# Reordering the projection filler jobs: the short-conv triples move up beside the pool jobs, and the last q/k/v projections go to the end

A Trainium2 kernel in Tile, reviewed for correctness before it was run.

## The reference

~~~python
import math
import jax, jax.numpy as jnp
from jax import lax
import numpy as np
D_MODEL = 1024
BATCH = 1
SEQ = 1024
DEPTH = 1
ATTN_WIDTH = D_MODEL // 2
ATTN_HEAD_DIM = 64
ATTN_QK_DIM = ATTN_HEAD_DIM // 2
ATTN_HEADS = ATTN_WIDTH // ATTN_HEAD_DIM
POOL_WIDTH = D_MODEL // 4
POOL_WINDOWS = (2, 4, 8, 16)
POOL_GROUPS = len(POOL_WINDOWS)
POOL_GROUP_DIM = POOL_WIDTH // POOL_GROUPS
CONV_WIDTH = D_MODEL // 4
CONV_GROUPS = 4
CONV_K = 3
MIX_WIDTH = ATTN_WIDTH + POOL_WIDTH + CONV_WIDTH
IN_WIDTH = 3 * ATTN_WIDTH + POOL_WIDTH + 3 * CONV_WIDTH
D_FF = ((8 * D_MODEL // 3 + 255) // 256) * 256
Q_BLOCK = 128
EPS = 1e-6
kernel_name = "hymba_style_diffattn_pool_shortconv_encoder"
def rmsnorm(x, g):
    xf = x.astype(jnp.float32)
    y = xf * lax.rsqrt(jnp.mean(xf * xf, axis=-1, keepdims=True) + EPS)
    return (y * g.astype(jnp.float32)).astype(x.dtype)
def alibi_slopes(n_heads):
    return jnp.asarray(np.array([2.0 ** (-8.0 * (h + 1) / n_heads) for h in range(n_heads)], dtype=np.float32))
def diff_attention(q, k, v, lam, slopes):
    b_, s_ = q.shape[0], q.shape[1]
    nblk = s_ // Q_BLOCK
    scale = ATTN_QK_DIM ** -0.5
    qb = q.reshape(b_, nblk, Q_BLOCK, ATTN_HEADS, 2, ATTN_QK_DIM).transpose(1, 0, 2, 3, 4, 5)
    kpos = jnp.arange(s_)
    def one_block(args):
        qi, blk = args
        qpos = blk * Q_BLOCK + jnp.arange(Q_BLOCK)
        dist = jnp.abs(qpos[:, None] - kpos[None, :]).astype(jnp.float32)
        bias = -slopes[:, None, None] * dist[None]
        s = jnp.einsum('bqhpd,bkhpd->bphqk', qi, k).astype(jnp.float32) * scale + bias
        p = jax.nn.softmax(s, axis=-1)
        w = p[:, 0] - lam * p[:, 1]
        return jnp.einsum('bhqk,bkhd->bqhd', w.astype(v.dtype), v)
    out = lax.map(one_block, (qb, jnp.arange(nblk)))
    return out.transpose(1, 0, 2, 3, 4).reshape(b_, s_, ATTN_HEADS, ATTN_HEAD_DIM)
def multiscale_pool(u, w_pool, pool_scale):
    b_, s_, _ = u.shape
    uf = u.astype(jnp.float32)
    csum = jnp.concatenate([jnp.zeros((b_, 1, POOL_WIDTH), jnp.float32), jnp.cumsum(uf, axis=1)], axis=1)
    t = jnp.arange(s_)
    pooled = []
    for g, w in enumerate(POOL_WINDOWS):
        cg = csum[..., g * POOL_GROUP_DIM:(g + 1) * POOL_GROUP_DIM]
        lo = jnp.clip(t - w // 2, 0, s_)
        hi = jnp.clip(t + w - w // 2, 0, s_)
        total = jnp.take(cg, hi, axis=1) - jnp.take(cg, lo, axis=1)
        cnt = (hi - lo).astype(jnp.float32)
        pooled.append(total / cnt[None, :, None])
    pooled = jnp.stack(pooled, axis=2)
    diff = pooled - uf.reshape(b_, s_, POOL_GROUPS, POOL_GROUP_DIM)
    mixed = jnp.einsum('bsgc,gcd->bsgd', diff, w_pool.astype(jnp.float32))
    return (mixed.reshape(b_, s_, POOL_WIDTH) * pool_scale.astype(jnp.float32)).astype(u.dtype)
def short_gated_conv(b_gate, c_gate, xh, conv_w):
    u = c_gate * xh
    up = jnp.pad(u, ((0, 0), (1, 1), (0, 0)))
    y = conv_w[0] * up[:, :-2] + conv_w[1] * up[:, 1:-1] + conv_w[2] * up[:, 2:]
    return b_gate * y
def modulate(h, shift, scale):
    return h * (1.0 + scale[:, None, :]) + shift[:, None, :]
def setup_inputs(seed: int = 0) -> dict:
    key = jax.random.key(seed)
    ks = jax.random.split(key, 20)
    f32 = jnp.float32
    n = lambda k, shape, s: jax.random.normal(k, shape, f32) * s
    return {
        "x": n(ks[0], (BATCH, SEQ, D_MODEL), 1.0),
        "c": n(ks[1], (BATCH, D_MODEL), 1.0),
        "w_ada": n(ks[2], (DEPTH, D_MODEL, 6 * D_MODEL), D_MODEL ** -0.5),
        "b_ada": n(ks[3], (DEPTH, 6 * D_MODEL), 0.02),
        "g_mix": 1.0 + n(ks[4], (DEPTH, D_MODEL), 0.1),
        "w_in": n(ks[5], (DEPTH, D_MODEL, IN_WIDTH), D_MODEL ** -0.5),
        "lambda_q1": n(ks[6], (DEPTH, ATTN_QK_DIM), 0.1),
        "lambda_k1": n(ks[7], (DEPTH, ATTN_QK_DIM), 0.1),
        "lambda_q2": n(ks[8], (DEPTH, ATTN_QK_DIM), 0.1),
        "lambda_k2": n(ks[9], (DEPTH, ATTN_QK_DIM), 0.1),
        "g_subln": 1.0 + n(ks[10], (DEPTH, ATTN_WIDTH), 0.1),
        "w_pool": n(ks[11], (DEPTH, POOL_GROUPS, POOL_GROUP_DIM, POOL_GROUP_DIM), POOL_GROUP_DIM ** -0.5),
        "pool_scale": 1.0 + n(ks[12], (DEPTH, POOL_WIDTH), 0.1),
        "conv_w": n(ks[13], (DEPTH, CONV_K, CONV_WIDTH), 0.5),
        "w_out": n(ks[14], (DEPTH, MIX_WIDTH, D_MODEL), MIX_WIDTH ** -0.5),
        "g_ffn": 1.0 + n(ks[15], (DEPTH, D_MODEL), 0.1),
        "w_gate_up": n(ks[16], (DEPTH, D_MODEL, 2 * D_FF), D_MODEL ** -0.5),
        "w_down": n(ks[17], (DEPTH, D_FF, D_MODEL), D_FF ** -0.5),
        "g_final": 1.0 + n(ks[18], (D_MODEL,), 0.1),
    }
def reference(x, c, w_ada, b_ada, g_mix, w_in, lambda_q1, lambda_k1, lambda_q2, lambda_k2,
              g_subln, w_pool, pool_scale, conv_w, w_out, g_ffn, w_gate_up, w_down, g_final):
    b_, s_, _ = x.shape
    slopes = alibi_slopes(ATTN_HEADS)
    c_act = jax.nn.silu(c)
    o_q, o_k, o_v = ATTN_WIDTH, 2 * ATTN_WIDTH, 3 * ATTN_WIDTH
    o_p = o_v + POOL_WIDTH
    o_b, o_c = o_p + CONV_WIDTH, o_p + 2 * CONV_WIDTH
    for l in range(DEPTH):
        mod = c_act @ w_ada[l] + b_ada[l]
        sh1, sc1, gt1, sh2, sc2, gt2 = jnp.split(mod, 6, axis=-1)
        h = modulate(rmsnorm(x, g_mix[l]), sh1, sc1)
        proj = h @ w_in[l]
        q = proj[..., :o_q].reshape(b_, s_, ATTN_HEADS, 2, ATTN_QK_DIM)
        k = proj[..., o_q:o_k].reshape(b_, s_, ATTN_HEADS, 2, ATTN_QK_DIM)
        v = proj[..., o_k:o_v].reshape(b_, s_, ATTN_HEADS, ATTN_HEAD_DIM)
        u_pool = proj[..., o_v:o_p]
        b_gate, c_gate, x_conv = proj[..., o_p:o_b], proj[..., o_b:o_c], proj[..., o_c:]
        lambda_init = 0.8 - 0.6 * math.exp(-0.3 * l)
        lam = (jnp.exp(jnp.sum(lambda_q1[l].astype(jnp.float32) * lambda_k1[l].astype(jnp.float32)))
               - jnp.exp(jnp.sum(lambda_q2[l].astype(jnp.float32) * lambda_k2[l].astype(jnp.float32)))
               + lambda_init)
        attn = diff_attention(q, k, v, lam, slopes)
        attn = rmsnorm(attn, g_subln[l].reshape(ATTN_HEADS, ATTN_HEAD_DIM)) * (1.0 - lambda_init)
        y_a = attn.reshape(b_, s_, ATTN_WIDTH)
        y_b = multiscale_pool(u_pool, w_pool[l], pool_scale[l])
        y_c = short_gated_conv(b_gate, c_gate, x_conv, conv_w[l])
        mixed = jnp.concatenate([y_a, y_b, y_c], axis=-1) @ w_out[l]
        x = x + gt1[:, None, :] * mixed
        h = modulate(rmsnorm(x, g_ffn[l]), sh2, sc2)
        gate, up = jnp.split(h @ w_gate_up[l], 2, axis=-1)
        x = x + gt2[:, None, :] * ((jax.nn.silu(gate) * up) @ w_down[l])
    return rmsnorm(x, g_final)
_drawn_inputs = setup_inputs
def setup_inputs(seed=0):
    import zlib
    import numpy as np
    out = dict(_drawn_inputs(seed))
    spreads = {}
    factors = {'lambda_q1': 8.0, 'lambda_k1': 8.0, 'lambda_q2': 6.15, 'lambda_k2': 8.0}
    for name, (base, spread) in spreads.items():
        noise = np.random.default_rng([zlib.crc32(name.encode()), seed]).standard_normal(out[name].shape)
        drawn = base * np.exp(spread * noise) if base else spread * noise
        out[name] = __import__('jax').numpy.asarray(drawn.astype(out[name].dtype))
    for name, factor in factors.items():
        out[name] = (out[name] * factor).astype(out[name].dtype)
    return out
~~~

## The kernel before

This version deadlocked:

~~~text
DeadlockException: Deadlock detected!
Tile stq_3170 (needed by I-3171, InstDMACopy from kernel.py::279) is waiting for a slot of tag 'stq' (without tag= or offset=, a tile's tag is its name) of pool 'ap' (bufs=2); all of that tag's slots are held by stq_1946, stq_2585.
Tile stk_3175 (needed by I-3176, InstDMACopy from kernel.py::279) is waiting for a slot of tag 'stk' (without tag= or offset=, a tile's tag is its name) of pool 'ap' (bufs=2); all of that tag's slots are held by stk_1951, stk_2590.
Tile cU_4074 (needed by I-4075, InstMemset from kernel.py::353) is waiting for a slot of tag 'pU' of pool 'sp' (bufs=1); all of that tag's slots are held by cU_3433.
Tile whi_3444 (needed by I-3446, InstTensorCopy from kernel.py::135) is waiting for a slot of tag 'hi' of pool 'wst' (bufs=2); all of that tag's slots are held by whi_3009, whi_3205.
Tile raw_3853 (needed by I-3854, InstDMACopy from kernel.py::130) is waiting for a slot of tag 'raw' (without tag= or offset=, a tile's tag is its name) of pool 'wst' (bufs=2); all of that tag's slots are held by raw_3442, raw_3686.
Tile wada2_3226 (needed by I-3227, InstDMACopy from kernel.py::398) is waiting for a slot of tag 'wad' of pool 'sp' (bufs=1); all of that tag's slots are held by wada2_3021.
Tile ptv_3051 (needed by I-3052, InstMatmult from kernel.py::297) is waiting for a slot of tag 'mm' of pool 'psM' (bufs=2); all of that tag's slots are held by pp0_3023, ptv_3045.
[cut]
~~~

Parts that the change does not touch are left out, as marked.

~~~python
from collections import deque
from contextlib import ExitStack
import concourse.bass as bass
import concourse.tile as tile
from concourse import mybir
from concourse._compat import with_exitstack
F32 = mybir.dt.float32
F32R = mybir.dt.float32r
I32 = mybir.dt.int32
BF16 = mybir.dt.bfloat16
AF = mybir.ActivationFunctionType
ALU = mybir.AluOpType
AX = mybir.AxisListType
PSUM = bass.MemoryType.PSUM
DRAM = bass.MemoryType.DRAM
P = 128
S = 1024
D = 1024
NK = D // P
NH = 8
DQ = 32
DV = 64
DFF = 2816
NF = DFF // P
EPS = 1e-6
LAMBDA_INIT = 0.8 - 0.6
QSCALE = DQ ** -0.5
WINDOWS = (2, 4, 8, 16)
NB = 24
PRIO_START, PRIO_SCORE, PRIO_TAIL, PRIO_LOAD, PRIO_DONE = 50, 70, 75, 0, 0
PRE_STEPS, FILL_END = 14, 66
MM_US, AV_US, GEMV_US = 0.232, 3.8, 1.3
# ... lines 33 to 39 left out
):
# ... lines 41 to 45 left out
    const = ctx.enter_context(tc.tile_pool(name="const", bufs=1))
    dram = ctx.enter_context(tc.tile_pool(name="dram", bufs=1, space=DRAM))
    wst = ctx.enter_context(tc.tile_pool(name="wst", bufs=2))
    small = ctx.enter_context(tc.tile_pool(name="small", bufs=4))
    qk_dram = {(a, j): dram.tile([2, P, S], F32R, name=f"{a}_dram{j}") for a in "qk" for j in range(4)}
    x1_dram = dram.tile([8, P, D], F32, name="x1_dram")
    gt_dram = dram.tile([2, D], F32, name="gt_dram")
    t_dram = dram.tile([3, P, 4, S // 2], F32, name="t_dram")
    a_dram = dram.tile([7, NF // 2, P, S // 2], F32, name="a_dram")
    y_dram = dram.tile([NK, P, S], F32, name="y_dram")
    est = ExitStack()
    early = est.enter_context(tc.tile_pool(name="early", bufs=1))
    ist = ExitStack()
    init = ist.enter_context(tc.tile_pool(name="init", bufs=1))
    NV = 84
    vcol = const.tile([P, NV], F32, name="vcol")
    nc.sync.dma_start(vcol, vecs)
    tab = const.tile([P, P + 34], F32, name="tab")
# ... lines 64 to 66 left out
    ones = const.tile([P, 1], F32, name="ones")
    nc.vector.memset(ones, 1.0)
    cz = early.tile([P, 8, 32], F32, name="cz")
    nc.vector.memset(cz, 0.0)
    cact = init.tile([P, 8], F32, name="cact")
    nc.scalar.activation(cact, vcol[:, 76:84], AF.Silu)
    nc.vector.tensor_copy(cz[:, :, 0], cact)
    modc = const.tile([P, 48], F32, name="modc")
    amul = const.tile([P, 2, NK], F32, name="amul")
    gs8 = early.tile([P, 4], F32, name="gs8")
    neglam = early.tile([P, 1], F32, name="neglam")
    psM = ctx.enter_context(tc.tile_pool(name="psM", bufs=2, space=PSUM))
    psS = est.enter_context(tc.tile_pool(name="psS", bufs=2, space=PSUM))
    psT = est.enter_context(tc.tile_pool(name="psT", bufs=2, space=PSUM))
    hst = ExitStack()
    hpool = hst.enter_context(tc.tile_pool(name="hpool", bufs=1, side="right"))
    hh = [hpool.tile([P, S], F32R, tag=f"hh{k}", name=f"hh{k}") for k in range(NK)]
    hl = [hpool.tile([P, S], F32R, tag=f"hl{k}", name=f"hl{k}") for k in range(NK)]
    def inv_sqrt(dst, v, eng):
        n = v.shape[1]
        i = small.tile([P, 8], I32, tag="ni", name="ni")[:, :n]
        t = small.tile([P, 8], F32, tag="nt", name="nt")[:, :n]
# ... lines 89 to 99 left out
    RS = float(2 ** 26)
    def inv_rms(dst, s, b):
        w = small.tile([P, 4], F32, tag="nw", name="nw")
# ... lines 103 to 117 left out
    def row_cols(pc, rows):
        for i in range(4):
            nc.tensor.transpose(pc[:, i * P:(i + 1) * P], rows[:, i * P:(i + 1) * P], ident)
        cols = small.tile([P, 4], F32, tag="cols", name="cols")
# ... lines 122 to 124 left out
    def mod_cols(rows, n, pool, tag):
        cols = row_cols(pool.tile([P, 512], F32, tag=tag, name="pc"), rows)
        nc.vector.tensor_tensor(modc[:, 4 * n:4 * n + 4], cols, vcol[:, 4 * n:4 * n + 4], op=ALU.add)
    def prep(src, hi_eng, lo_eng, pool=wst, bufs=2):
        raw = pool.tile([P, NK, P], F32, tag="raw", name="raw", bufs=bufs)
        nc.sync.dma_start(raw, src)
        hi = pool.tile([P, NK, P], F32R, tag="hi", name="whi", bufs=bufs)
        lo = pool.tile([P, NK, P], F32R, tag="lo", name="wlo", bufs=bufs)
# ... lines 133 to 139 left out
    pq = psS.tile([P, S], F32, tag="S", name="pq")
    pk = psS.tile([P, S], F32, tag="S", name="pk")
    with ExitStack() as st:
        sx = st.enter_context(tc.tile_pool(name="sx", bufs=1))
        sw = st.enter_context(tc.tile_pool(name="sw", bufs=2))
        xt, wad = [], {}
        def load_x(u):
            for t in range(4 * u, 4 * u + 4, 2):
                a = sw.tile([P, 2, D], F32, tag="wada", name="x2", bufs=9)
                for i in range(2):
                    nc.sync.dma_start(a[:, i], x[(t + i) * P:(t + i + 1) * P, :])
                    xt.append(a[:, i])
        def load_ada(q):
            for n in (q, 4 + q):
                wad[n] = sw.tile([P, 8, 256], F32, tag="wada", name="wada", bufs=9)
# ... lines 155 to 158 left out
        load_ada(0)
        w0.append(prep(w_in[4], nc.scalar, nc.vector))
        for q in range(1, 4):
            load_ada(q)
        lamv = init.tile([P, 4, DQ], F32, name="lamv")
        nc.sync.dma_start(lamv.rearrange("p a b -> p (a b)"), lams4.to_broadcast([P, 4 * DQ]))
        nc.vector.tensor_scalar(gs8, vcol[:, 64:68], 1.0 - LAMBDA_INIT, None, op0=ALU.mult)
        ss = sx.tile([P, 8], F32, name="ss")
        rs = sx.tile([P, 8], F32, name="rs")
        rs2 = sx.tile([P, 8], F32, name="rs2")
        xT = sx.tile([P, NK, S], F32, name="xT")
        sqd = sx.tile([P, S], F32, name="sqd")
# ... lines 171 to 176 left out
        def x_tile(t):
            nc.vector.tensor_scalar(xt[t], xt[t], rs2[:, t:t + 1], None, op0=ALU.mult)
            for g, (pool, tag) in enumerate(((psM, "mm"), (psT, "pt"))):
                pt = pool.tile([P, 512], F32, tag=tag, name="ptx")
# ... lines 181 to 189 left out
        def gemv(q):
            pgs[q] = pt = psT.tile([P, 512], F32, tag="pt", name="pg")
# ... lines 192 to 196 left out
        def mod_fin(q):
            rows = sw.tile([P, 512], F32, tag="rows", name="rows", bufs=1)
            nc.scalar.copy(rows, pgs[q])
            cols = row_cols(psT.tile([P, 512], F32, tag="pt", name="pc"), rows)
# ... lines 201 to 232 left out
        lamp = init.tile([P, 2, DQ], F32, name="lamp")
        nc.vector.tensor_tensor(lamp[:, 0, :], lamv[:, 0, :], lamv[:, 1, :], op=ALU.mult)
        nc.vector.tensor_tensor(lamp[:, 1, :], lamv[:, 2, :], lamv[:, 3, :], op=ALU.mult)
        lams = init.tile([P, 2], F32, name="lams")
        nc.vector.tensor_reduce(lams, lamp, axis=AX.X, op=ALU.add)
        lame = init.tile([P, 2], F32, name="lame")
# ... lines 239 to 242 left out
    ap = est.enter_context(tc.tile_pool(name="ap", bufs=1))
    diag = ap.tile([P, NH, P], BF16, name="diag")
    ident_bf = ap.tile([P, P], BF16, name="ident_bf")
# ... lines 246 to 248 left out
    sp_ = sst.enter_context(tc.tile_pool(name="sp", bufs=1, side="right"))
    def proj_steps(w, done):
        hi, lo = w
        pp = []
        for half in range(2):
            pp.append(psM.tile([P, 512], F32, tag="mm", name=f"pp{half}"))
# ... lines 255 to 263 left out
    def spill(pair, which, parts, scale):
        th = sp_.tile([P, S], F32R, tag="pU", name="qkh", bufs=1)
        tl = sp_.tile([P, S], F32R, tag="pA", name="qkl", bufs=1)
# ... lines 267 to 274 left out
    def load_stack(h, which):
        tt = ap.tile([P, 2, S], F32R, tag="st" + which, name="st" + which, bufs=2)
# ... lines 277 to 285 left out
    def vdone(pair):
        def fn(pp):
            vT = sp_.tile([P, S], F32, tag="pB", name="vT", bufs=1)
            for u in range(2):
                nc.scalar.copy(vT[:, u * 512:(u + 1) * 512], pp[u])
            def late():
                vn = ap.tile([P, NK, P], F32, tag="vn", name="vn", bufs=2)
                for u in range(2):
                    pt = psM.tile([P, 512], F32, tag="mm", name="ptv")
# ... lines 295 to 303 left out
    def pooldone(ci):
        def fn(pp):
            W = 1040
            U = sp_.tile([P, W], F32, tag="pU", name="pU", bufs=1)
            A = sp_.tile([P, W], F32, tag="pA", name="pA", bufs=1)
            B = sp_.tile([P, W], F32, tag="pB", name="pB", bufs=1)
# ... lines 310 to 314 left out
            g.tensor_tensor(A[:, 1:1039], U[:, 0:1038], U[:, 1:1039], op=ALU.add)
            if ci == 0:
                g.tensor_tensor(B[64:P, 2:1038], A[64:P, 1:1037], A[64:P, 3:1039], op=ALU.add)
            else:
# ... lines 319 to 321 left out
            for pr, T in ((slice(0, 64), A), (slice(64, P), B)):
                for e0, c0 in ((8, 1), (1024, 9)):
                    g.tensor_tensor(T[pr, e0:e0 + 8], T[pr, e0:e0 + 8], cnt[pr, ci, c0:c0 + 8], op=ALU.mult)
                    g.tensor_tensor(U[pr, e0:e0 + 8], T[pr, e0:e0 + 8], U[pr, e0:e0 + 8], op=ALU.subtract)
                nc.vector.scalar_tensor_tensor(U[pr, 16:1024], T[pr, 16:1024], cnt[pr, ci, 0:1], U[pr, 16:1024],
                                       op0=ALU.mult, op1=ALU.subtract)
            wp = sp_.tile([P, P], F32, tag="wp", name="wp", bufs=1)
            nc.gpsimd.memset(wp, 0.0)
            nc.sync.dma_start(wp[0:64, 0:64], w_pool[2 * ci])
            nc.sync.dma_start(wp[64:P, 64:P], w_pool[2 * ci + 1])
            def late():
                for u in range(2):
                    pt = psM.tile([P, 512], F32, tag="mm", name="ptp")
                    nc.tensor.matmul(pt, wp, U[:, 8 + u * 512:8 + (u + 1) * 512], start=True, stop=True)
                    ys = ap.tile([P, 512], F32, tag="ysf", name="ys", bufs=1)
                    nc.scalar.activation(ys, pt, AF.Copy, scale=vcol[:, 68 + ci:69 + ci])
                    ystore(4 + ci, ys, u * 512, 512)
            late.at = 13
            return late
        return fn
    cv = {}
    def conv_c(ci):
        def fn(pp):
            cs = sp_.tile([P, S], F32, tag="pA", name="cs", bufs=1)
            for u in range(2):
                nc.scalar.copy(cs[:, u * 512:(u + 1) * 512], pp[u])
            cv["c"] = cs
        return fn
    def conv_x(ci):
        def fn(pp):
            U = sp_.tile([P, 1026], F32, tag="pU", name="cU", bufs=1)
            nc.gpsimd.memset(U[:, 0:1], 0.0)
            nc.gpsimd.memset(U[:, 1025:1026], 0.0)
            for u in range(2):
                nc.vector.tensor_tensor(U[:, 1 + u * 512:1 + (u + 1) * 512], pp[u],
                                        cv["c"][:, u * 512:(u + 1) * 512], op=ALU.mult)
            t = sp_.tile([P, S], F32, tag="pB", name="ct", bufs=1)
            w = lambda i: vcol[:, 70 + 2 * i + ci:71 + 2 * i + ci]
            nc.scalar.activation(t, U[:, 0:1024], AF.Copy, scale=w(0))
            nc.vector.scalar_tensor_tensor(t, U[:, 1:1025], w(1), t, op0=ALU.mult, op1=ALU.add)
            nc.vector.scalar_tensor_tensor(t, U[:, 2:1026], w(2), t, op0=ALU.mult, op1=ALU.add)
            cv["t"] = t
        return fn
    def conv_b(ci):
        def fn(pp):
            for u in range(2):
                ys = ap.tile([P, 512], F32, tag="ysf", name="ysc", bufs=1)
                nc.vector.tensor_tensor(ys, pp[u], cv["t"][:, u * 512:(u + 1) * 512], op=ALU.mult)
                ystore(6 + ci, ys, u * 512, 512)
        return fn
    ada_rows = {}
    def ada_steps(n, u, wt):
        pt = psM.tile([P, 512], F32, tag="mm", name="pga")
        for j in range(4):
            q = 32 * j
            nc.tensor.matmul(pt[q:q + 32, :], cz[:, 4 * u + j, :], wt[:, j, :],
                             start=True, stop=True, tile_position=(0, q))
        yield GEMV_US
        if u == 0:
            ada_rows[n] = sp_.tile([P, 512], F32, tag="rows", name="rows2", bufs=1)
            nc.scalar.copy(ada_rows[n], pt)
            return None
        rows = ada_rows[n]
        nc.vector.tensor_tensor(rows, rows, pt, op=ALU.add)
        def late():
            if 6 <= n < 10:
                mod_cols(rows, n, psM, "mm")
            else:
                pb = psM.tile([P, 512], F32, tag="mm", name="pb")
                nc.tensor.matmul(pb[0:1, :], ones, rows, start=True, stop=True)
                r1 = ap.tile([P, 512], F32, tag="ysf", name="row1", bufs=1)
                nc.scalar.copy(r1[0:1, :], pb[0:1, :])
                nc.sync.dma_start(gt_dram[n // 6:n // 6 + 1, (n % 2) * 512:(n % 2) * 512 + 512], r1[0:1, :])
        return late
    def ada_load(n, u):
        wt = sp_.tile([P, 4, 512], F32, tag="wad", name="wada2", bufs=1)
        nc.sync.dma_start(wt, w_ada2[n - 4, u])
        return wt
    yn, ctxs = {}, {}
    def qk(u, p):
        h, qb = u // 8, u % 8
        if qb % 4 == 0 and p == 0:
            ctxs[u // 4] = {"zt": small.tile([P, 2, 4], F32, tag="zt", name="zt"), "dt": []}
        zt = ctxs[u // 4]["zt"]
        slot = qb % 4
        Q, K = stacks[("q", h)], stacks[("k", h)]
        qs = slice(qb * P, (qb + 1) * P)
        sp = psS.tile([P, S], F32, tag="S", name="sp")
        for half in range(2):
            nc.tensor.matmul(sp[:, half * 512:(half + 1) * 512], Q[:96 + NB, p, qs],
                             K[:96 + NB, p, half * 512:(half + 1) * 512],
                             start=True, stop=(half != qb // 4))
        nc.tensor.matmul(sp[:, qs], ident_bf, diag[:, h, :], start=False, stop=True)
        nm = small.tile([P, 1], F32, tag="nm", name="nm")
        nc.vector.tensor_reduce(nm, sp, axis=AX.X, op=ALU.max, negate=True)
        e = ap.tile([P, S], F32, tag="E", name="E", bufs=5)
        nc.scalar.activation(e, sp, AF.Exp, bias=nm, accum_out=zt[:, p, slot:slot + 1])
        ctxs[u // 4].setdefault(slot, []).append(e)
    def combine_e(u):
        cx = ctxs[u // 4]
        slot = u % 4
        zt, E = cx["zt"], cx[slot]
        r = small.tile([P, 1], F32, tag="r", name="r")
        nc.vector.reciprocal(r, zt[:, 1, slot:slot + 1])
        nr = small.tile([P, 1], F32, tag="nr", name="nr")
        nc.vector.scalar_tensor_tensor(nr, zt[:, 0, slot:slot + 1], neglam, r, op0=ALU.mult, op1=ALU.mult)
        nc.vector.scalar_tensor_tensor(E[0], E[1], nr, E[0], op0=ALU.mult, op1=ALU.add)
    def transpose_e(u, g):
        cx = ctxs[u // 4]
        slot = u % 4
        E = cx[slot]
        if slot % 2 == 0 and g == 0:
            cx["dt"].append(ap.tile([P, NK, 256], F32, tag="dt", name="dt", bufs=2))
        dt = cx["dt"][-1]
        pt = psT.tile([P, 512], F32, tag="pt", name="ptd")
        for t in range(4):
            kc = 4 * g + t
            nc.tensor.transpose(pt[:, t * P:(t + 1) * P], E[0][:, kc * P:(kc + 1) * P], ident)
        nc.scalar.copy(dt[:, 4 * g:4 * g + 4, (slot % 2) * P:(slot % 2 + 1) * P],
                       pt.rearrange("p (a b) -> p a b", b=P))
    def tail_av(w):
        h = w // 2
        cx = ctxs[w]
        vn = vnat[h // 2]
        c0 = (h % 2) * DV
        po = psT.tile([P, 512], F32, tag="pt", name="po")
        for kc in range(NK):
            for sub in range(2):
                nc.tensor.matmul(po[sub * 64:sub * 64 + 64, :256], vn[:, kc, c0:c0 + DV],
                                 cx["dt"][sub][:, kc, :], start=(kc == 0), stop=(kc == NK - 1),
                                 tile_position=(0, sub * 64))
        oT = ap.tile([P, 256], F32, tag="oT", name="oT", bufs=2)
        nc.scalar.copy(oT, po[:, :256])
        cx["oT"] = oT
    def tail_norm(w):
        h = w // 2
        cx = ctxs[w]
        zt, oT = cx["zt"], cx["oT"]
        pn = psT.tile([P, 512], F32, tag="pt", name="pn")
        for j in range(2):
            nc.tensor.transpose(pn[:, j * P:(j + 1) * P], oT[:, j * P:(j + 1) * P], ident)
        o4 = ap.tile([P, 4, DV], F32, tag="o4", name="o4", bufs=2)
        nc.scalar.copy(o4.rearrange("p (s j) d -> p s j d", s=2),
                       pn[:, :256].rearrange("p (j s d) -> p s j d", j=2, s=2))
        sq = ap.tile([P, 4, DV], F32, tag="sq", name="sq", bufs=1)
        nc.vector.tensor_tensor(sq, o4, o4, op=ALU.mult)
        ms = small.tile([P, 4], F32, tag="ms", name="ms")
        nc.vector.tensor_reduce(ms, sq, axis=AX.X, op=ALU.add)
        z2 = small.tile([P, 4], F32, tag="z2", name="z2")
        nc.vector.scalar_tensor_tensor(z2, zt[:, 0, :], EPS, zt[:, 0, :], op0=ALU.mult, op1=ALU.mult)
        vv = small.tile([P, 4], F32, tag="vv", name="vv")
        nc.vector.scalar_tensor_tensor(vv, ms, 1.0 / DV, z2, op0=ALU.mult, op1=ALU.add)
        rr = small.tile([P, 4], F32, tag="rr", name="rr")
        inv_sqrt(rr, vv, nc.vector)
        key = (h // 2, w % 2)
        if key not in yn:
            yn[key] = ap.tile([P, 4, P], F32, tag="yn", name="yn", bufs=2)
        c0 = (h % 2) * DV
        nc.vector.tensor_tensor(yn[key][:, :, c0:c0 + DV], o4,
                                rr.unsqueeze(2).to_broadcast([P, 4, DV]), op=ALU.mult)
    def tail_y(w):
        h = w // 2
        if h % 2 == 0:
            return
        pair, win = h // 2, w % 2
        yt = yn[(pair, win)]
        py = psT.tile([P, 512], F32, tag="pt", name="py")
        for b in range(4):
            nc.tensor.transpose(py[:, b * P:(b + 1) * P], yt[:, b, :], ident)
        ys = ap.tile([P, 512], F32, tag="ysa", name="ysa", bufs=1)
        nc.scalar.activation(ys, py, AF.Copy, scale=gs8[:, pair:pair + 1])
        ystore(pair, ys, win * 512, 512)
    def job(fc, done):
        def load():
            with tc.high_priority(PRIO_LOAD):
                return prep(w_in[fc], nc.scalar, nc.vector)
        def fin(pp):
            with tc.high_priority(PRIO_DONE):
                return done(pp)
        return load, (lambda w: proj_steps(w, fin))
    def ada_job(n, u):
        return (lambda: ada_load(n, u)), (lambda w: ada_steps(n, u, w))
    def gate_bc(r, gt):
        n = 2 + 3 * r
        m = wst.tile([P, D], F32, tag="lo", name="m_bc")
        nc.sync.dma_start(gt, b_ada[0:1, n * D:(n + 1) * D].to_broadcast([P, D]))
        nc.sync.dma_start(m, gt_dram[r:r + 1, :].to_broadcast([P, D]))
        nc.vector.tensor_tensor(gt, gt, m, op=ALU.add)
        return gt
    jobs = [job(8, vdone(0))]
    for j in range(1, 4):
        jobs.append(job(j, lambda pp, j=j: spill(j, "q", pp, QSCALE)))
        jobs.append(job(4 + j, lambda pp, j=j: spill(j, "k", pp, 1.0)))
        if j < 3:
            jobs.append(job(11 + j, pooldone(j - 1)))
        jobs.append(job(8 + j, vdone(j)))
    for ci in range(2):
        jobs.append(job(16 + ci, conv_c(ci)))
        jobs.append(job(18 + ci, conv_x(ci)))
        jobs.append(job(14 + ci, conv_b(ci)))
    n_proj = len(jobs)
    halves = [ada_job(n, u) for n in range(4, 12) for u in range(2)]
    first = n_proj - len(halves)
    jobs = deque(y for i, x in enumerate(jobs) for y in ([x] if i < first else [x, halves[i - first]]))
    woh, wol, wor = {}, {}, {}
    K_EARLY, K_LATE = (4, 5, 6, 7, 0, 1, 2), 3
    gates = {}
    def wo_raw(k):
        raw = wor[k] = wst.tile([P, D], F32, tag=("raw", "hi", "lo", "raw")[len(wor) % 4], name="wor")
        nc.sync.dma_start(raw, w_out[k * P:(k + 1) * P, :])
        nc.vector.tensor_tensor(raw, raw, gates[0], op=ALU.mult)
    def wo_split(k):
        if k not in wor:
            wo_raw(k)
        woh[k] = hpool.tile([P, D], F32R, tag=f"hh{k}", name=f"woh{k}")
        wol[k] = hpool.tile([P, D], F32R, tag=f"hl{k}", name=f"wol{k}")
        nc.scalar.copy(woh[k], wor[k])
        nc.vector.tensor_tensor(wol[k], wor[k], f(woh[k]), op=ALU.subtract)
    po_ = {}
    def switch_load():
        gates[0] = gate_bc(0, sp_.tile([P, 1040], F32, tag="pU", name="gt1", bufs=1)[:, :D])
        for k in K_EARLY[:3]:
            wo_raw(k)
    def switch_steps(_):
        while state["late"]:
            state["late"].popleft()[1]()
        for k in K_EARLY + (K_LATE,):
            wo_split(k)
        sst.close()
        po_["A"] = hst.enter_context(tc.tile_pool(name="opA", bufs=1, side="right"))
        po_["x"] = [po_["A"].tile([P, 512], F32, tag="xt", name="xt", bufs=3)]
        y_load(0)
        yield 0.0
    yops = {}
    def y_load(t):
        if t in yops or t > 7:
            return
        pool, ts_ = po_["A"], slice(t * P, (t + 1) * P)
        yr = pool.tile([P, 7, P], F32, tag="yr", name="yr")
        nc.sync.dma_start(yr[:, 0:4], y_dram[4:8, :, ts_].rearrange("k p n -> p k n"))
        nc.sync.dma_start(yr[:, 4:7], y_dram[0:3, :, ts_].rearrange("k p n -> p k n"))
        yh = pool.tile([P, 7, P], F32R, tag="yh", name="yh", bufs=2)
        yl = pool.tile([P, 7, P], F32R, tag="yl", name="yl", bufs=2)
        nc.scalar.copy(yh, yr)
        nc.vector.tensor_tensor(yl, yr, f(yh), op=ALU.subtract)
        yops[t] = yh, yl
    def out_early(t):
        def gen(_):
            y_load(t)
            yh, yl = yops[t]
            for u in range(2):
                us = slice(u * 512, (u + 1) * 512)
                xt = po_["x"].pop() if po_["x"] else po_["A"].tile([P, 512], F32, tag="xt", name="xt", bufs=3)
                nc.sync.dma_start(xt, x[t * P:(t + 1) * P, us])
                po = psM.tile([P, 512], F32, tag="mm", name="po")
                for j, k in enumerate(K_EARLY):
                    for i, (a, b) in enumerate(((yh, woh), (yl, woh), (yh, wol))):
                        nc.tensor.matmul(po, a[:, j, :], b[k][:, us], start=(j == 0 and i == 0),
                                         stop=(j == 6 and i == 2))
                    if j in (1, 3, 5):
                        if u == 0 and j == 3:
                            y_load(t + 1)
                        yield 6 * MM_US
                nc.vector.tensor_tensor(xt, xt, po, op=ALU.add)
                nc.sync.dma_start(x1_dram[t, :, us], xt)
                yield 3 * MM_US
        return (lambda: None), gen
    jobs.append((switch_load, switch_steps))
    jobs.extend(out_early(t) for t in range(8))
    x1t = {}
    def x1_rows(g, tiles):
        pool, cs = po_["A"], slice(g * 512, (g + 1) * 512)
        yr = pool.tile([P, 4, P], F32, tag="yr", name="yr")
        nc.sync.dma_start(yr, y_dram[K_LATE, :, cs].rearrange("p (t n) -> p t n", n=P))
        yh = pool.tile([P, 4, P], F32R, tag="yh", name="yh", bufs=2)
        yl = pool.tile([P, 4, P], F32R, tag="yl", name="yl", bufs=2)
        nc.scalar.copy(yh, yr)
        nc.vector.tensor_tensor(yl, yr, f(yh), op=ALU.subtract)
        for t, xt in zip(range(4 * g, 4 * g + 4), tiles):
            x1t[t] = xt
            nc.sync.dma_start(xt, x1_dram[t])
            for u in range(2):
                us = slice(u * 512, (u + 1) * 512)
                po = psM.tile([P, 512], F32, tag="mm", name="po")
                for i, (a, b) in enumerate(((yh, woh), (yl, woh), (yh, wol))):
                    nc.tensor.matmul(po, a[:, t % 4, :], b[K_LATE][:, us], start=(i == 0), stop=(i == 2))
                nc.vector.tensor_tensor(xt[:, us], xt[:, us], po, op=ALU.add)
            nc.sync.dma_start(x1_dram[t], xt)
    def norm_rows(ts_, junk):
        n = len(ts_)
        s2 = small.tile([P, 4], F32, tag="s2", name="s2")
        for i, t in enumerate(ts_):
            nc.scalar.activation(junk(), x1t[t], AF.Square, accum_out=s2[:, i:i + 1])
        r2 = small.tile([P, 4], F32, tag="r2", name="r2")
        nc.vector.tensor_scalar(s2[:, :n], s2[:, :n], 1.0 / D, EPS, op0=ALU.mult, op1=ALU.add)
        inv_sqrt(r2[:, :n], s2[:, :n], nc.vector)
        for i, t in enumerate(ts_):
            nc.vector.tensor_scalar(x1t[t], x1t[t], r2[:, i:i + 1], None, op0=ALU.mult)
    fill_us = n_proj * 48 * MM_US + len(halves) * GEMV_US + 15 * AV_US + 8 * 42 * MM_US
    state = {"cur": None, "next": None, "late": deque()}
    prog = [0.0]
    def feed():
        if state["next"] is None and jobs:
            load, gen = jobs.popleft()
            state["next"] = gen(load())
    def step():
        if state["cur"] is None:
            feed()
            state["cur"], state["next"] = state["next"], None
            if state["cur"] is None:
                if state["late"]:
                    state["late"].popleft()[1]()
                    return True
                return False
            feed()
        try:
            prog[0] += next(state["cur"])
            for x in list(state["late"]):
                x[0] -= 1
                if x[0] == 0:
                    state["late"].remove(x)
                    x[1]()
        except StopIteration as e:
            state["cur"] = None
            if e.value:
                state["late"].append([getattr(e.value, "at", 3), e.value])
        return True
    spill(0, "q", (pq[:, :512], pq[:, 512:]), QSCALE)
    spill(0, "k", (pk[:, :512], pk[:, 512:]), 1.0)
    load_stack(0, "q")
    load_stack(0, "k")
    NU = NH * 8
    for _ in range(PRE_STEPS):
        step()
    base = prog[0]
    def pump(c):
        goal = base + (fill_us - base) * c / FILL_END
        while prog[0] < goal and step():
            pass
    order_pe = ExitStack()
    order_pe.enter_context(tc.manual_schedule(engines={mybir.EngineType.PE}))
    for u in range(NU + 5):
        b = u - 1
        live = u < NU
        if live:
            h = u // 8
            if u % 8 == 0 and h + 1 < NH:
                while ("k", (h + 1) // 2) not in spilled:
                    step()
                load_stack(h + 1, "q")
                load_stack(h + 1, "k")
            with tc.high_priority(PRIO_SCORE):
                qk(u, 0)
        with tc.high_priority(PRIO_SCORE):
            if 0 <= b < NU:
                combine_e(b)
        pump(u + 0.25)
        with tc.high_priority(PRIO_TAIL):
            if b % 4 == 0 and b >= 4 and b // 4 <= 2 * NH:
                tail_av(b // 4 - 1)
                prog[0] += AV_US
        if live:
            pump(u + 0.5)
            with tc.high_priority(PRIO_SCORE):
                qk(u, 1)
            pump(u + 0.75)
        with tc.high_priority(PRIO_SCORE):
            if 0 <= b < NU:
                transpose_e(b, 0)
        with tc.high_priority(PRIO_TAIL):
            if b % 4 == 1 and b >= 5:
                tail_norm(b // 4 - 1)
            if b % 4 == 3 and b >= 7:
                tail_y(b // 4 - 1)
        pump(u + 1)
        with tc.high_priority(PRIO_SCORE):
            if 0 <= b < NU:
                transpose_e(b, 1)
        if u == NU + 3:
            while step():
                pass
            x1_rows(0, [wst.tile([P, D], F32, tag=g, name="x1") for g in ("raw", "hi", "lo", "raw")])
            norm_rows(range(4), lambda: ap.tile([P, S], F32, tag="E", name="junk", bufs=5))
    order_pe.close()
    est.close()
    H = S // 2
    fst = ExitStack()
    fp = fst.enter_context(tc.tile_pool(name="fp", bufs=1))
    psB = ctx.enter_context(tc.tile_pool(name="psB", bufs=1, space=PSUM))
    bm = {n: [fp.tile([P, 4, H], F32R, name=f"{n}{x}") for x in "hl"] for n in ("b11", "b21", "b22", "t1")}
# ... lines 712 to 714 left out
    def bank():
        return psB.tile([P, H], F32, tag="g", name="g", bufs=6)
    wt, bk = {}, {}
    def w_raw(fi, up):
        raw = (gq if up else wst).tile([P, NK, P], F32, tag="raw", name="raw", bufs=1 if up else 2)
        nc.sync.dma_start(raw, w_gate_up[NF * up + fi])
        return raw
    def w_pair(pool, th, tl, raw, n=NK, bufs=2):
        hi = pool.tile([P, n, P], F32R, tag=th, name=th, bufs=bufs)
        lo = pool.tile([P, n, P], F32R, tag=tl, name=tl, bufs=bufs)
# ... lines 725 to 731 left out
    def w_s12(fi):
        w = wt[fi]
        g, u = w["g"], w["u"]
        a = gr.tile([P, NK, P], F32, tag="sr", name="s12", bufs=2)
# ... lines 736 to 739 left out
    def w_s34(fi):
        w = wt[fi]
        g, u = w["g"], w["u"]
        b = gr.tile([P, NK, P], F32, tag="sr", name="s34", bufs=2)
# ... lines 744 to 760 left out
    with ExitStack() as st:
        op = st.enter_context(tc.tile_pool(name="op", bufs=1))
# ... lines 763 to 766 left out
        def transpose2(t):
            xh = x1t[t]
            ht = op.tile([P, NK, P], F32, tag="ht", name="ht", bufs=5)
            for u in range(2):
                pt = psM.tile([P, H], F32, tag="mm", name="pth")
# ... lines 772 to 806 left out
        x1_rows(1, [hpool.tile([P, D], F32, tag=f"hh{k}", name="x1") for k in (4, 5)] +
                [op.tile([P, D], F32, tag="x1", name="x1", bufs=2) for _ in range(2)])
# ... lines 809 to 813 left out
        norm_rows((4, 5, 6, 7), lambda: hpool.tile([P, D], F32, tag="hh6", name="junk"))
# ... lines 815 to 817 left out
        gr = ctx.enter_context(tc.tile_pool(name="gr", bufs=1, side="right"))
        gst = ExitStack()
        gq = gst.enter_context(tc.tile_pool(name="gq", bufs=1, side="right"))
        gt2 = gr.tile([P, D], F32, name="gt2")
        w_up(0)
        part = slice(0, 3 * P)
        for n in ("t2", "t3", "t4"):
            bm[n] = [gq.tile([P, 4, H], F32R, name=f"{n}{x}") for x in "hl"]
# ... lines 826 to 835 left out
    gp = fst.enter_context(tc.tile_pool(name="gp", bufs=1))
    ev = {}
    def tmp(n):
        return gp.tile([P, H], F32, tag=n, name=n)
# ... lines 840 to 850 left out
    def s2(fi):
        w, e = wt[fi], ev[fi]
        act = gp.tile([P, S], F32, tag="act", name="act", bufs=2)
# ... lines 854 to 872 left out
        ss = gp.tile([P, 3, H], F32, tag="ss", name="ss")
# ... lines 874 to 896 left out
    NM = NF // 2
    wd = w_down.rearrange("(m two p) n -> two p m n", two=2, p=P)
    B, late = {}, deque()
    def a_in(i, m, n):
        if i:
            raw = B["rq"].tile([P, 2, H], F32, tag="araw", name="araw", bufs=3)[:, :n]
        else:
            raw = gr.tile([P, 2, H], F32, tag="sr", name="araw", bufs=2)[:, :n]
        B["in"] = nc.sync.dma_start(raw, a_dram[i, m:m + n].rearrange("m p n -> p m n"))
        return raw
    def pair(pool, th, tl, raw, n):
        if n < 2:
            hi, lo = (B["rq"].tile([P, 1, H], F32R, tag="1" + t, name="s" + t) for t in (th, tl))
        else:
            hi, lo = (pool.tile([P, 2, H], F32R, tag=t, name="s" + t, bufs=2) for t in (th, tl))
# ... lines 912 to 921 left out
    def down(ai, get, acc, done=None, nt=0):
        held = []
        for m, n in ms:
# ... lines 925 to 930 left out
            if m + 2 * nt >= NM:
                held.append((m, n, ops))
                continue
            for i in range(n):
# ... lines 935 to 942 left out
    def banks(lo):
        if lo:
            return [psM.tile([P, H], F32, tag="mm", name="acc") for _ in range(2)] + [bank(), bank()]
        return [bank() for _ in range(4)]
    def open_blocks():
        fst.close()
        rp = ctx.enter_context(tc.tile_pool(name="rp", bufs=1))
        rq = B["rq"] = ctx.enter_context(tc.tile_pool(name="rq", bufs=1, side="right"))
        for n in ("11", "21"):
            B[n] = rp.tile([P, NM, H], F32, name="b" + n)
        rp = ctx.enter_context(tc.tile_pool(name="rp2", bufs=1))
        B["22"] = rp.tile([P, NM, H], F32, name="b22")
        B["12"] = rq.tile([P, NM, H], F32, name="b12")
        B["ca"] = rp.tile([P, 4, D], F32, name="ca")
        B["u"] = rq.tile([P, 4, H], F32, name="u")
        B["g"] = rp.tile([P, D], F32, name="gfin")
        B["sq"] = rq.tile([P, H], F32, name="sq")
        B["ssq"] = rq.tile([P, 8, 2], F32, name="ssq")
# ... lines 961 to 991 left out
    def get_11(m, n):
        if m == 2:
            open_blocks()
        if m < 2:
            raw = wst.tile([P, 2, H], F32, tag="raw", name="rawd")[:, :n]
# ... lines 997 to 1011 left out
    def after(fn, acc):
        for t in range(4):
            late.append(lambda t=t: fn(t, acc[t]))
    def ev1(t, acc):
        nc.scalar.copy(us[:, t], acc)
# ... lines 1017 to 1020 left out
    def x1_in(t):
        xr = B["rq"].tile([P, D], F32, tag="xr", name="xr", bufs=2)
# ... lines 1023 to 1036 left out
    def roots(t0, t1):
        n = t1 - t0
        v = small.tile([P, 8], F32, tag="r3", name="r3")
# ... lines 1040 to 1056 left out
    def ev5(t, acc):
# ... lines 1058 to 1066 left out
        if t == 3:
            r = roots(0, 4)
            for i in range(4):
                late.append(lambda i=i: finish(ca[:, i], i, r[:, i:i + 1]))
    def ev7(t, acc):
        xs[t] = xr = x1_in(4 + t)
# ... lines 1073 to 1092 left out
_OUTS = [((1, 1024, 1024), 'float32')]
# ... lines 1094 to 1116 left out
def _constants():
# ... lines 1118 to 1138 left out
    for p in range(P):
        for ci in range(2):
            w = WINDOWS[2 * ci + p // 64]
            n = np.minimum(pos + w - w // 2, S) - np.maximum(pos - w // 2, 0)
            inv = (1.0 / n).astype(np.float32)
            cnt[p, ci, 0] = 1.0 / w
            cnt[p, ci, 1:9] = inv[:8]
            cnt[p, ci, 9:17] = inv[-8:]
    tab = np.concatenate([ident, cnt.reshape(P, 34)], axis=1)
    return {"k_tab": tab, "k_diag": diag, "k_kb": kb, "k_qb": qb}
def kernel(**inputs):
# ... lines 1150 to 1156 left out
    for name, a in _arrays(inputs).items():
        arrays[f"in_{name}_dram"] = a
        args.append(nc.dram_tensor(f"in_{name}_dram", a.shape, _mybir.dt.from_np(a.dtype), kind="ExternalInput").ap())
    for i, (shape, dtype) in enumerate(_OUTS):
        dt = _mybir.dt.from_np(_np.dtype(dtype))
        args.append(nc.dram_tensor(f"out_{i}_dram", shape, dt, kind="ExternalOutput").ap())
# ... lines 1163 to 1167 left out
~~~

## The change

The filler jobs run on TensorE between the attention score matmuls, in a fixed PE order. The previous order projected v for head pair 3 while the two `vn` slots still belonged to pairs 1 and 2, so a PE transpose waited on an attention tail that came later in the same PE order. The new order issues each conv triple (c, x, b) right after `vdone(j)` for j = 1, 2 and leaves q3, k3 and v3 for last. The v of pairs 2 and 3 then arrives closer to its first use, with no additional SBUF.

~~~diff
--- before.py
+++ after.py
@@ -514,12 +514,12 @@
         jobs.append(job(4 + j, lambda pp, j=j: spill(j, "k", pp, 1.0)))
         if j < 3:
             jobs.append(job(11 + j, pooldone(j - 1)))
         jobs.append(job(8 + j, vdone(j)))
-    for ci in range(2):
-        jobs.append(job(16 + ci, conv_c(ci)))
-        jobs.append(job(18 + ci, conv_x(ci)))
-        jobs.append(job(14 + ci, conv_b(ci)))
+        if j < 3:
+            jobs.append(job(15 + j, conv_c(j - 1)))
+            jobs.append(job(17 + j, conv_x(j - 1)))
+            jobs.append(job(13 + j, conv_b(j - 1)))
     n_proj = len(jobs)
     halves = [ada_job(n, u) for n in range(4, 12) for u in range(2)]
     first = n_proj - len(halves)
     jobs = deque(y for i, x in enumerate(jobs) for y in ([x] if i < first else [x, halves[i - first]]))
~~~

## The check

The check is the build for the chip, then a run in the instruction-level simulator with its race detector on. The run must end, and the outputs must be finite and agree with the reference within bounds. The ways it can end:

A. it passes
B. a data race: two accesses to the same memory (SBUF, PSUM or DRAM) that nothing orders, a PSUM bank conflict among them
C. a semaphore race: a wait that different increments can meet, or an increment or clear that is not ordered with a wait and can change what the wait sees
D. deadlock or hang: instructions wait on each other for ever, whether the build finds the cycle, the simulator stops, or the run times out
E. NaN or inf turns up in an output or on the way
F. wrong values: finite, but they differ from the reference by more than the check allows
G. a read of memory that was never written or still holds another tile's data, or an access out of bounds
H. the build refuses the kernel: no space, an operand or instruction that the hardware rules do not allow, or a check of the builder such as low-precision accumulation
I. the chip stops the program with an error

## The review, before the run

**The old cycle.** `ptv_3051` waits for `ptv_3045`, whose copy needs a third `vn` tile (bufs=2). With v3 at index 11, its late part is traced near u=30. `vn(1)` is freed only by `tail_av(7)` at u=33, later in the manual PE order. The new order closes this:
- v2 takes index 11. It needs `vn(0)`, freed by `tail_av(3)` at u=17.
- v3's late part runs in the switch near u=48. It needs `vn(1)`, freed at u=33, and is first used by `tail_av(12)` at u=53.

**sp tags with bufs=1.**
- pU: pool U is released by its late matmuls (`late.at = 13`). Assuming eight yields per projection, that is 1+8+1+3, three yields into conv_c and before conv_x writes `cU`.
- pA: `cs` lives from c to x, and no other pA user lies between.
- pB: `vT` is released two yields into conv_c, before `ct`. `ct` is released at conv_b, before the next pool.
- `rows`, `wad` and the `wst` slots keep their job/half alternation. Safe.

**psM.** The late parts run while only pp0 is live, so they cycle through the other bank, drained by engines with no later PE dependence. Safe.

**Stacks.** k2 completes at about u=24. k3 is forced at u=40 by `while ("k", (h + 1) // 2) not in spilled`. Heads 4 and 6 load after their spills. Safe.

**Switch.** v3's late part is now flushed by `while state["late"]` before `sst.close()`, so `vT` is read before its pool closes. Safe.

**Least trusted: `y_load(0)` in `switch_steps` against `tail_y(10)`.** `y_load` reads `y_dram[0:3, :, ts_]`, which includes pair 2. Pair 2, window 0 is stored only by `tail_y(10)` (w=10, h=5). That is traced when b=47, so u=48, after `pump(48.75)`. The switch must therefore be traced no earlier than `pump(49)`.

The pacing, assuming a projection job yields 48 MM_US in all:
- `fill_us` = 200.45 + 20.8 + 57 + 77.95 = 356.2.
- Base after 14 steps is about 13 × 1.392 = 18.1, so the rate is 5.12 per u.
- All projections and halves cost 221.25. Eleven `AV_US` additions (u=5..45) bring prog to 263.05.
- `pump(48)`, at the end of u=47, has goal 264.0. It finishes h15, then runs `switch_steps` including `y_load(0)`.
- `y_load(1)` follows at about `pump(48.25)`.

Both loads are traced before `tail_y(10)`. Even with base 0, the switch falls at c=48.74 and so runs at `pump(48.75)`, still too early.

The deadlock message's tile numbers support this scale. About 585 ids span eight u, and `cU_4074` lands near u=44.4 as predicted. The remaining 17.5 us then put the switch at 47.8. The reorder leaves the total unchanged. The forced steps at u=40 only run ahead, and the pump idles afterwards.

Nothing in `y_load` or `out_early` checks that pair 2 is stored. Tile follows trace order, so it makes the later store wait for the read (WAR), and the load fetches `y_dram[2, :, 0:256]` before anything has written it. That is ordered, so it is no race. The DRAM still holds NaN, which goes through `yh`/`yl` and the K_EARLY accumulation into x1 rows 0..255 and the output.

`y_load(2)` at about u=50.7 and `y_load(4)` at about u=55 come after their stores (u=48, u=52). `x1_rows(0)` at u=67 follows `tail_y(14)` at u=64.

**Other.** Shapes, dtypes, column indices (15+j, 17+j, 13+j map to 16, 18, 14 and 17, 19, 15) and SBUF sizes match the old jobs. Numerics do not change. No manual semaphores appear in the code shown.

Chances: A 0.20, B 0.02, C 0.01, D 0.12, E 0.41, F 0.05, G 0.17, H 0.01, I 0.01.

Forecast: E.

## The result

The version produced NaN or inf.

~~~text
NonfiniteError: y_dram_78 has 16384 nan elements, 33.33333333333333%
~~~

## The repair

A later version passed the same check. Against the failing version:

~~~diff
--- before.py
+++ after.py
@@ -485,18 +485,19 @@
             return
         pair, win = h // 2, w % 2
         yt = yn[(pair, win)]
         py = psT.tile([P, 512], F32, tag="pt", name="py")
         for b in range(4):
             nc.tensor.transpose(py[:, b * P:(b + 1) * P], yt[:, b, :], ident)
         ys = ap.tile([P, 512], F32, tag="ysa", name="ysa", bufs=1)
         nc.scalar.activation(ys, py, AF.Copy, scale=gs8[:, pair:pair + 1])
         ystore(pair, ys, win * 512, 512)
+        y_ready.add((pair, win))
     def job(fc, done):
         def load():
             with tc.high_priority(PRIO_LOAD):
                 return prep(w_in[fc], nc.scalar, nc.vector)
         def fin(pp):
             with tc.high_priority(PRIO_DONE):
                 return done(pp)
         return load, (lambda w: proj_steps(w, fin))
     def ada_job(n, u):
@@ -546,34 +547,37 @@
         while state["late"]:
             state["late"].popleft()[1]()
         for k in K_EARLY + (K_LATE,):
             wo_split(k)
         sst.close()
         po_["A"] = hst.enter_context(tc.tile_pool(name="opA", bufs=1, side="right"))
         po_["x"] = [po_["A"].tile([P, 512], F32, tag="xt", name="xt", bufs=3)]
         y_load(0)
         yield 0.0
-    yops = {}
+    yops, y_ready = {}, set()
     def y_load(t):
-        if t in yops or t > 7:
+        if t in yops or t > 7 or (2, t // 4) not in y_ready:
             return
         pool, ts_ = po_["A"], slice(t * P, (t + 1) * P)
         yr = pool.tile([P, 7, P], F32, tag="yr", name="yr")
         nc.sync.dma_start(yr[:, 0:4], y_dram[4:8, :, ts_].rearrange("k p n -> p k n"))
         nc.sync.dma_start(yr[:, 4:7], y_dram[0:3, :, ts_].rearrange("k p n -> p k n"))
         yh = pool.tile([P, 7, P], F32R, tag="yh", name="yh", bufs=2)
         yl = pool.tile([P, 7, P], F32R, tag="yl", name="yl", bufs=2)
         nc.scalar.copy(yh, yr)
         nc.vector.tensor_tensor(yl, yr, f(yh), op=ALU.subtract)
         yops[t] = yh, yl
     def out_early(t):
         def gen(_):
             y_load(t)
+            while t not in yops:
+                yield None
+                y_load(t)
             yh, yl = yops[t]
             for u in range(2):
                 us = slice(u * 512, (u + 1) * 512)
                 xt = po_["x"].pop() if po_["x"] else po_["A"].tile([P, 512], F32, tag="xt", name="xt", bufs=3)
                 nc.sync.dma_start(xt, x[t * P:(t + 1) * P, us])
                 po = psM.tile([P, 512], F32, tag="mm", name="po")
                 for j, k in enumerate(K_EARLY):
                     for i, (a, b) in enumerate(((yh, woh), (yl, woh), (yh, wol))):
                         nc.tensor.matmul(po, a[:, j, :], b[k][:, us], start=(j == 0 and i == 0),
@@ -629,19 +633,22 @@
             feed()
             state["cur"], state["next"] = state["next"], None
             if state["cur"] is None:
                 if state["late"]:
                     state["late"].popleft()[1]()
                     return True
                 return False
             feed()
         try:
-            prog[0] += next(state["cur"])
+            took = next(state["cur"])
+            if took is None:
+                return False
+            prog[0] += took
             for x in list(state["late"]):
                 x[0] -= 1
                 if x[0] == 0:
                     state["late"].remove(x)
                     x[1]()
         except StopIteration as e:
             state["cur"] = None
             if e.value:
                 state["late"].append([getattr(e.value, "at", 3), e.value])
~~~

## Which parts matter

Each of these was run through the same check:

- only the part of the repair at lines 571 to 571 (from `yh, yl = yops[t]`) of the failing version: produced NaN or inf, as before
- only the part of the repair at lines 638 to 638 (from `prog[0] += next(state["cur"])`) of the failing version: produced NaN or inf, as before
- the repair without its part at lines 494 to 494 (from `def job(fc, done):`) of the failing version: produced NaN or inf ("NonfiniteError: x1_dram_74 has 131072 nan elements, 100%")

## Why

**The fault.** `y_load` copies the early blocks of `y_dram` into `yr`. One of its loads is `nc.sync.dma_start(yr[:, 4:7], y_dram[0:3, :, ts_].rearrange("k p n -> p k n"))`, which needs head pairs 0, 1 and 2 for 128 tokens. In the failing version the only condition is `if t in yops or t > 7:`. Nothing asks whether pair 2 has been stored. The moment of the call is set by `pump`, through estimated microseconds.

**Order of events.** Between accesses to the same bytes, trace order is the order Tile preserves.
- `tail_y(w)` is called at `b = 4w + 7`, and `u = b + 1`. Pair 0 is stored at u = 16 and 20 and pair 1 at u = 32 and 36. Pair 2 is stored at u = 48 (w = 10, tokens 0–511) and u = 52 (w = 11).
- At u = 48 that call follows `pump(48.75)`.
- The projections and halves cost 18 × 48 × 0.232 + 16 × 1.3 ≈ 221.25. Eleven `AV_US` additions up to u = 45 bring `prog[0]` to about 263.05.
- With a base near 18.1, the goal of the last pump at u = 47 is about 264.0. `switch_steps` therefore runs there and calls `y_load(0)`. `y_load(1)` comes one 1.39 µs yield later, also before the store.

These figures assume 48 `MM_US` per projection, because the body of `proj_steps` is left out.

**The message.** The load reads 3 × 128 × 128 = 49152 elements. The 16384 NaN elements are exactly one pair's 128 × 128 block, 33.33 %. Pairs 0 and 1 were stored long before, so the missing block is pair 2. The store is traced after the load, so the load is not made to wait for it.

**The reorder.** It let this version pass the build and reach the simulator. The `y_load` code and the total work are unchanged by it, so the version before very probably carried the same early load behind its deadlock (not run).

**The repair.** Two lines carry it together: `y_ready.add((pair, win))` after `ystore`, and the guard `(2, t // 4) not in y_ready` in `y_load`. The load can now only be traced after the pair-2 store of its window, and Tile then orders the two. This is a cure: the data read is the data written.

The other parts make a refused load usable. `while t not in yops:` with `yield None` lets `out_early` wait. In `step`, `if took is None:` with `return False` ends the pump, so that later attention steps can be traced.

The runs of parts agree.
- The waiting loop alone gave NaN as before: an unguarded `y_load` always fills `yops`, so the loop is never entered.
- The `step` change alone gave NaN as before: nothing yields `None`.
- Without `y_ready.add`, every load is refused. `while step():` at `u == NU + 3` stops at once, and `x1_rows(0)` loads an `x1_dram[t]` that `out_early` never stored. That is 128 × 1024 = 131072 elements, 100 %, as reported.

The guard without the waiting loop would fail at `yops[t]` while tracing, and the guard and loop without the `step` change would add `None` to `prog[0]` (neither run).

**Not settled.** The message does not say whether `y_load(0)` or `y_load(1)` was caught, since both would show the same count. It also does not name the pair; that follows from the `tail_y` schedule.

## On a chip

Yes, the kernel's own order is wrong: pair 2's block is loaded before it is stored, so a chip would multiply whatever bytes that scratch DRAM held by `woh[2]` and `wol[2]` and add the product into `x1_dram` for about the first 256 tokens, with nothing in the code to notice. This rests on the code; the NaN comes from the simulator's fill of unwritten memory, and nothing shown says what the chip's DRAM holds at that point.

## The review in hindsight

The forecast E and its cause were right. The deciding step was to place a producer and a consumer that belong to two different schedules on one axis. It found `tail_y(10)` at u = 48 "after `pump(48.75)`" and the switch at `pump(48)`. It then tested the weak input: "Even with base 0, the switch falls at c=48.74 and so runs at `pump(48.75)`, still too early." That made the conclusion hold for any base, given 48 `MM_US` per projection.

It also saw why Tile would not help: the later store is made to wait for the read, so the accesses are ordered and no race is reported. That kept the letter away from B.

One detail went too far down the path. The review let the NaN travel "through `yh`/`yl` and the K_EARLY accumulation" to the output. The check stopped at the read of `y_dram` itself.

Its account of the old deadlock fits this version getting past the build, but no run isolates that explanation.

## What to carry to other kernels

Where filler work is paced by estimated time, compare the trace position of each load from scratch DRAM with the trace position of the store that feeds it, block by block. Tile orders conflicting accesses as the code issues them, so a load issued too early is ordered, raises no race and reads unwritten bytes. Under Tile, let the load be traced on a record that the store has been traced rather than on the pace (the record itself orders nothing on the chip; Tile's dependency does), and give the consumer a way to yield until the record is there; the runs above show that each of the two waiting parts by itself leaves the NaN, and that leaving out the record starves the consumer.
